# A change to a kernel

A Trainium2 kernel in raw Bass. Each change is traced through the code before it is run; then its result is given, and at the end why.

## The inputs

From the reference program:

~~~python
D_MODEL = 1024
BATCH = 1
SEQ = 256
DEPTH = 2
CHUNK = 64
EPS = 1e-6
NEG_INF = -1e30
MIX_W = D_MODEL
N_HEADS_A = 16
N_KV_A = 2
GROUP_A = N_HEADS_A // N_KV_A
HEAD_DIM_A = MIX_W // N_HEADS_A
WINDOW = 128
WINDOW_CHUNKS = -(-WINDOW // CHUNK)
WIN_KEYS = WINDOW_CHUNKS * CHUNK
N_BUCKETS = 32
MAX_DISTANCE = 128
D_RNN = MIX_W
N_BLOCKS_RG = 8
BLOCK_RG = D_RNN // N_BLOCKS_RG
CONV_W = 4
RG_C = 8.0
N_HEADS_C = 4
DK_C = MIX_W // 2
DV_C = MIX_W
DK_HEAD_C = DK_C // N_HEADS_C
DV_HEAD_C = DV_C // N_HEADS_C
GATE_RANK = 16
GATE_TAU = 16.0
N_BRANCH = 3
D_FF = 2816
N_MOD = 9
IN_SPLITS = (N_HEADS_A * HEAD_DIM_A, N_KV_A * HEAD_DIM_A, N_KV_A * HEAD_DIM_A,
             D_RNN, D_RNN,
             DK_C, DK_C, DV_C, DV_C, GATE_RANK)
IN_WIDTH = sum(IN_SPLITS)
IN_OFFSETS = tuple(int(o) for o in np.cumsum(IN_SPLITS)[:-1])
kernel_name = 'chunk_causal_hybrid_swa_rglru_gla'
~~~

The reference program's inputs, by name, type and shape:

~~~text
x: float32 [1, 256, 1024]
c: float32 [1, 1024]
w_ada: float32 [2, 1024, 9216]
b_ada: float32 [2, 9216]
norm_g: float32 [2, 3, 1024]
w_ff_in: float32 [2, 2, 1024, 5632]
w_ff_out: float32 [2, 2, 2816, 1024]
w_in: float32 [2, 1024, 6416]
qk_norm_g: float32 [2, 2, 64]
attn_sinks: float32 [2, 16]
rel_bias: float32 [32, 16]
conv_w: float32 [2, 4, 1024]
conv_b: float32 [2, 1024]
rg_w: float32 [2, 2, 8, 128, 128]
rg_b: float32 [2, 2, 1024]
rg_lambda: float32 [2, 1024]
gla_wg: float32 [2, 16, 512]
gla_bg: float32 [2, 512]
gla_norm_g: float32 [2, 256]
w_branch: float32 [2, 3, 1024, 1024]
w_gate: float32 [2, 1024, 3072]
b_gate: float32 [2, 3072]
w_out: float32 [2, 1024, 1024]
~~~

## The kernel

This version passes the check below. Parts that the changes do not touch are left out, as marked.

~~~python
from contextlib import ExitStack
import numpy as np
import concourse.bass as bass
from concourse import mybir
F32 = mybir.dt.float32
F32R = mybir.dt.float32r
BF16 = mybir.dt.bfloat16
ACT = mybir.ActivationFunctionType
ALU = mybir.AluOpType
AX = mybir.AxisListType
P = 128
DEPTH = 2
D = 1024
T = 256
C = D // P
FF = 2816
NF = FF // 256
CH = 64
HEADS, HD = 16, 64
# ... lines 20 to 25 left out
NREL = 320
W_Q, W_KV, W_XB, W_GB, W_QC, W_KC, W_VC, W_RC, W_GLR = 0, 1024, 1280, 2304, 3328, 3840, 4352, 5376, 6400
RAW = 4
SPLIT = 3
# ... lines 30 to 32 left out
K_L1, K_L2, K_L3, K_OUT = 35, 51, 67, 83
PAIRS = [(kind, b, j) for b, kind, js in ((1, "gate", (0, 1)), (1, "branch", (0, 1)), (1, "gate", (2, 3)), (1, "branch", (2, 3)),
                                          (2, "gate", (0, 1, 2, 3)), (2, "branch", (0, 1, 2, 3))) for j in js]
# ... lines 36 to 42 stand in the diff
PAIR_HALVES = [0, 1, 1, 1, 0, 1, 1, 1, 0, 1, 1, 1, 0, 1, 1, 1]
# ... lines 44 to 50 stand in the diff
    def did(self, ins):
        ins.then_inc(self.sem, 1)
        self.n += 1
    def wait(self, back=0):
        self.eng.wait_ge(self.sem, self.n - back)
# ... lines 56 to 60 left out
def ada_before(a):
    return a - sum(b < a for b in ADA_DIRECT)
# ... lines 63 to 68 left out
def build(nc, x, c, w_ada, b_ada, norm_g, w_ff_in, w_ff_out, w_in, qk_norm_g, attn_sinks, rel_bias,
# ... lines 70 to 72 left out
    with ctx:
# ... lines 74 to 77 left out
        raw = sb("raw", [RAW, 2048])
        w_hi = sb("w_hi", [SPLIT, 2048], F32R)
        sb("place_low", [48])
        w_lo = sb("w_lo", [SPLIT, 2048], F32R)
        rgw = sb("rgw", [2, 2, P])
        xT = sb("xT", [C, T])
        hf = sb("hf", [C, T])
        sb("place_h", [32])
        h_hi, h_lo = sb("h_hi", [C, T], F32R), sb("h_lo", [C, T], F32R)
# ... lines 87 to 102 left out
        rstd = sb("rstd", [2 * T])
# ... lines 104 to 134 left out
        bias = sb("bias", [HEADS, 192])
        ident, ones, halves = sb("ident", [P]), sb("ones", [P]), sb("halves", [P])
        dup = sb("dup", [2, 2, CH])
        eps, tiny = sb("eps", [1]), sb("tiny", [1])
        par, ph = sb("par", [DEPTH, NPAR]), sb("ph", [DEPTH, NPAR])
        sinks = sb("sinks", [DEPTH, HEADS])
        cond = sb("cond", [C])
        mod = sb("mod", [DEPTH, 72])
        ma, ms = sb("ma", [C]), sb("ms", [C])
# ... lines 144 to 146 left out
        prow = scratch[0:96, 0:512].rearrange("p (l a f) -> p l a f", l=DEPTH, a=2)
        xrow = hf[:, :, :].rearrange("p (m a) t -> p m (a t)", m=2)
        crow = scratch[0:C, 512:640]
        tabl = scratch[0:32, 640:656]
        bkt = scratch[0:32, 704:704 + NREL]
        brel = scratch[0:HEADS, 1024:1024 + NREL]
        lu = scratch[:, 1408:1408 + 6 * DEPTH * C].rearrange("p (n k) -> p n k", n=6)
        rel_scratch = nc.dram_tensor("rel_scratch", (HEADS, 16, NREL), F32, kind="Internal").ap()
        ps = ctx.enter_context(nc.psum_tensor("ps", [P, 8, 512], F32))
        y_psum = ps[:, 4:8, 384:512].rearrange("p (t m) q -> p t m q", t=2)
        loaded = [sem(f"slab_loaded{i}") for i in range(RAW)]
        eps_ready, sc_saved, sqa_ready = sem("eps_ready"), sem("scores_saved"), sem("square_ready")
# ... lines 159 to 165 stand in the diff
         max_ready, exp_ready, p_ready, pT_done, pT_act, pT_dve, pv_done, gel_ready, th_ready,
         gx_ready, ta_ready, a_ready, w_ready, root_ready, thrc_ready, rcs_ready, yhi_ready, y_ready,
         yb_ready, qi_ready, att_done, att_saved, att_masked, ksT_done, ksT_saved, gv_saved, kv_done,
         S_ready, o_done, oscaled, oT_done, masks_clear, yc_ready, gth_ready, br_used, ysp_hi,
# ... lines 170 to 176 stand in the diff
             "max_ready exp_ready p_ready pT_done pT_act pT_dve pv_done gelu_ready tanh_ready "
             "gx_ready ta_ready a_ready w_ready root_ready thrc_ready rcs_ready yhi_ready y_ready "
             "yb_ready qi_ready att_done att_saved att_masked ksT_done ksT_saved gv_saved kv_done "
# ... lines 180 to 198 left out
        def ff_slabs(l, f):
            k = SLABS * l + K_FF[f]
            gate_in = [k] + [k + 2 + 3 * j for j in range(NF - 1)]
            up_in = [k + 1] + [k + 4 + 3 * j for j in range(NF - 2)] + [k + 30]
            down = [k + 3 + 3 * j for j in range(NF - 2)] + [k + 31, k + 32]
            return gate_in, up_in, down
        def ff_ada(l, f):
            first = ADA_BLOCKS * l + (4 if f == 0 else 16)
            return first, (6 if f == 0 or l + 1 < DEPTH else 2)
        def ff_halves(l, f, j):
            first, blocks = ff_ada(l, f)
            return [2 * first + h for h in range(halves_before(FF_HALVES, j), halves_before(FF_HALVES, j + 1))
                    if h < 2 * blocks]
        def ff_closed(l, f, j):
            first, blocks = ff_ada(l, f)
            return [first + m for m in blocks_closed(FF_HALVES, j) if m < blocks]
        def ff_groups(l, f):
            first, blocks = ff_ada(l, f)
# ... lines 217 to 223 left out
        def pair_halves(l, n):
            first = 2 * (ADA_BLOCKS * l + 10)
# ... lines 226 to 245 left out
        def _(sp):
            def load(p, src, to=None, pair=False):
                if p >= RAW:
                    sp.wait_ge(lo_ready, p - RAW + 1)
# ... lines 250 to 256 left out
                for t, f in halves_of:
                    sp.dma_start(t, f).then_inc(loaded[slot], 16)
# ... lines 259 to 262 left out
            def ada(a):
                before = ada_previous(a)
                if before is not None:
                    if before in ADA_DIRECT:
                        sp.wait_ge(ada_done, before // 2 + 1)
                    else:
                        sp.wait_ge(ada_weighed, ada_before(before) + 1)
                l, b, q = a // (2 * ADA_BLOCKS), (a // 2) % ADA_BLOCKS, a % 2
                if a < ADA_START and b > 0:
                    for g in range(2):
                        col = D + 256 * g if b == 1 else D * g + 256 * b
                        sp.dma_start(ada_raw(a)[:, :, 256 * g:256 * g + 256],
                                     ada_v[:, 0, 4 * q:4 * q + 4, col:col + 256]).then_inc(ada_loaded[ada_slot(a)], 16)
                    return
                src = ada_v[:, l, 4 * q:4 * q + 4, b * 512:(b + 1) * 512]
                for h in range(2):
                    sp.dma_start(ada_raw(a)[:, 2 * h:2 * h + 2, :], src[:, 2 * h:2 * h + 2, :]).then_inc(ada_loaded[ada_slot(a)], 16)
            sp.dma_start(crow, c[0, :].rearrange("(r f) -> r f", f=P)).then_inc(c_loaded, 16)
            for m in range(2):
                sp.dma_start(xrow[:, m, :], x[0, m * P:(m + 1) * P, :]).then_inc(x_loaded, 16)
# ... lines 283 to 292 stand in the diff
                def win(col):
                    return in_v[:, l, :, col:col + 256]
                def win_pair(col, width, i):
# ... lines 296 to 301 left out
                def ff(f):
                    gate_in, up_in, down = ff_slabs(l, f)
# ... lines 304 to 348 left out
        def _(pool):
            pool.memset(ident[:, :], 0.0).then_inc(consts_ready, 1)
            pool.memset(ones[:, :], 1.0).then_inc(consts_ready, 1)
# ... lines 352 to 357 stand in the diff
            for n in range(4 * DEPTH):
                if n % 4 == 0:
                    pool.wait_ge(yb_ready, n + 4)
                    for half in range(2):
                        pool.memset(g_attm[64 * half:64 * half + 64, :, 64 - 64 * half:128 - 64 * half], 0.0).then_inc(masks_clear, 1)
# ... lines 363 to 365 left out
                for half in range(2):
                    rows = slice(64 * half, 64 * half + 64)
                    pool.affine_select(out=g_attm[rows, :, rows], in_=g_att[rows], compare_op=ALU.is_ge, fill=0.0,
# ... lines 369 to 371 left out
        def _(pe):
            mm = nc.tensor.matmul
            def slab_tile(p, t, outs, moving, n=C, rows=False, clear=True):
                hi, lo = moving
# ... lines 376 to 383 left out
            def product(p, bank, moving, group=None):
                pe.wait_ge(lo_ready, p + 1)
# ... lines 386 to 390 left out
            def rows_halves(p, bank, norm):
                pe.wait_ge(lo_ready, p + 1)
                w_of = [slab_kn(b, p % SPLIT) for b in (w_hi, w_lo)]
                last = None
                for step in range(C + LAG):
                    if step < C:
                        cc = step
                        pe.wait_ge(hhi_ready, C * norm + cc + 1)
# ... lines 399 to 402 left out
                    if step >= LAG:
                        cc = step - LAG
                        pe.wait_ge(h_ready, C * norm + cc + 1)
# ... lines 406 to 409 left out
            def stage(p, bank, first, end):
                pe.wait_ge(lo_ready, p + 1)
                w_of = [slab_kn(b, p % SPLIT) for b in (w_hi, w_lo)]
                last = None
                for step in range(first, end + 1):
                    if step < end:
                        pe.wait_ge(hhi_ready, step + 1)
                        for t in range(2):
                            for b in range(2):
                                mm(ps[:, bank, t * T:(t + 1) * T], w_of[b][:, step, t * P:(t + 1) * P], h_hi[:, step, :],
                                   start=step == 0 and b == 0 and t == 0, stop=False, skip_group_check=True)
                    if step > first:
                        cc = step - 1
                        pe.wait_ge(h_ready, cc + 1)
                        for t in range(2):
                            last = mm(ps[:, bank, t * T:(t + 1) * T], w_of[0][:, cc, t * P:(t + 1) * P], h_lo[:, cc, :],
                                      start=False, stop=cc == C - 1, skip_group_check=True)
                if end == C:
                    last.then_inc(slab_done, 1)
            def by_chunks(p, bank, moving, pieces_ready, before, per):
                pe.wait_ge(lo_ready, p + 1)
# ... lines 431 to 439 left out
            def ada(b):
                direct = 2 * b + 1 in ADA_DIRECT
                if b >= 2:
                    pe.wait_ge(ada_saved, b - 1)
                if direct:
                    pe.wait_ge(ada_loaded[ada_slot(2 * b + 1)], 32 * (ada_uses(2 * b + 1) + 1))
                pe.wait_ge(ada_weighed, ada_before(2 * b + 2))
                acc = ada_acc[:, b if b < 4 else b % 2, :]
                for t in range(4):
                    to, cols = ps[:, 6 + b % 2, t:t + 1], slice(t * P, (t + 1) * P)
                    if direct:
                        for cc in range(4):
                            mm(to, ada_raw(2 * b + 1)[:, cc, cols], cond[:, 4 + cc:5 + cc], start=cc == 0, stop=False)
                    last = mm(to, acc[:, cols], ones[:, 0:1], start=not direct, stop=True)
                last.then_inc(ada_done, 1)
            def stay_busy(bank, times):
                for _ in range(times):
                    mm(ps[:, bank, :], zw[:, 0:P], zw.unsqueeze(1).broadcast_to((P, 2, T)), start=True, stop=True)
            def ada_group(first, blocks, s=0):
                pe.wait_ge(fold_ready, 4)
                pe.wait_ge(ada_folded, folded_before(first + blocks))
                pe.wait_ge(ada_saved, first)
                mm(ps[:, 7, 0:16 * blocks], fold[:, :], ada_part[:, s:s + blocks, :].rearrange("p b n -> p (b n)"),
                   start=True, stop=True).then_inc(ada_done, blocks)
            pe.wait_ge(consts_ready, 3)
            pe.wait_ge(c_loaded, 16)
            nc.tensor.transpose(ps[:, 5, 0:C], crow, ident[0:C, 0:C]).then_inc(c_turned, 1)
            pe.wait_ge(cond_ready, 1)
            pe.wait_ge(x_loaded, 32)
            for b in range(4):
                for cc in range(2):
                    for m in range(2):
                        last = nc.tensor.transpose(ps[:, b, cc * T + m * P:cc * T + (m + 1) * P],
                                                   xrow[:, m, (2 * b + cc) * P:(2 * b + cc + 1) * P], ident[:, :])
                last.then_inc(x_turned, 1)
            for b in range(4):
                pe.wait_ge(sq_ready, b + 1)
# ... lines 477 to 492 stand in the diff
                    for b in banks:
                        pe.wait_ge(sq_ready, 4 * norm + b + 1)
                        for cc in (2 * b, 2 * b + 1):
                            last = mm(ps[:, 0, 0:T], ones[:, :], hf[:, cc, :], start=cc == 0, stop=cc == C - 1)
                    if banks[-1] == 3:
                        last.then_inc(ss_done, 1)
                def lead(p, first_bank, norm, *banks):
                    pe.wait_ge(lo_ready, p + 1)
                    pe.wait_ge(mlo_ready, norm)
                    for cc in range(C):
                        pe.wait_ge(xlo_ready, C * (norm - 1) + cc + 1)
# ... lines 504 to 511 left out
                def ff(f, q):
                    gate_in, up_in, down = ff_slabs(l, f)
                    norm = 3 * l + q
                    def out_block(p, j, hid, final=False):
                        pe.wait_ge(lo_ready, p + 1)
                        pe.wait_ge(hid_ready, hid)
                        for t in range(C):
                            last = slab_tile(p, t, ps[:, t // 2, (t % 2) * T:(t % 2 + 1) * T],
                                             (hid_h[j % 2], hid_l[j % 2]), n=2, rows=True, clear=j == 0 and t % 2 == 0)
                            if final and t in (1, 3, 5):
                                last.then_inc(bank_done, 1)
                            if final and t in (5, 7) and norm + 1 < 3 * DEPTH:
                                if t == 7:
                                    last.then_inc(slab_done, 1)
                                sums(norm + 1, (t - 5) // 2)
# ... lines 527 to 541 stand in the diff
                        lead(gate_in[0], 4, norm, *((3,) if q == 2 else (2, 3)))
                        lead(up_in[0], 6, norm)
                    for j in range(NF):
                        n = NF * (2 * l + f) + j
                        if j == 0 and norm:
                            pe.wait_ge(lead_scaled, norm)
                            rows_halves(gate_in[1], 4, norm)
                        elif j + 1 < NF:
                            pe.wait_ge(silu_ready, n + 1)
                            product(gate_in[j + 1], 4, (h_hi, h_lo))
# ... lines 552 to 565 left out
                pe.wait_ge(lo_ready, glr + 1)
# ... lines 567 to 572 left out
                pe.wait_ge(rstd_ready, 3 * l + 2)
# ... lines 574 to 587 left out
                def values(n):
                    pe.wait_ge(pT_act, 2 * n + 2)
                    pe.wait_ge(pT_dve, 2 * n + 2)
                    for hh in range(4):
                        t, rows = hh // 2, slice(64 * (hh % 2), 64 * (hh % 2) + 64)
                        v = slice(64 * t, 64 * t + 64)
                        first, second = (ps[rows, 4 + 2 * t + m, 384:512] for m in range(2))
# ... lines 595 to 598 left out
                for i in range(4):
# ... lines 600 to 613 left out
                    if i == 0:
# ... lines 615 to 622 left out
                        mm(ps[:, 6, :], halves[:, :], t512b[:, :], start=True, stop=True).then_inc(kss_done, 1)
# ... lines 624 to 644 left out
                    for hh in range(4):
                        t, rows = hh // 2, slice(64 * (hh % 2), 64 * (hh % 2) + 64)
# ... lines 647 to 666 left out
                def outputs(n):
# ... lines 668 to 670 left out
                    for m in range(2):
                        o = ps[:, 7, m * T:(m + 1) * T]
                        mm(o, g_attm[:, m, :], g_v[:, m, :], start=True, stop=False, skip_group_check=True)
                        for ch in (2 * m, 2 * m + 1):
                            if ch:
                                rows = slice(64 * (ch % 2), 64 * (ch % 2) + 64)
# ... lines 677 to 686 left out
                for i in range(4):
# ... lines 688 to 703 left out
                    pe.wait_ge(lo_ready, vc + 1)
# ... lines 705 to 726 left out
                    for ch in range(4):
                        rows, m = slice(64 * (ch % 2), 64 * (ch % 2) + 64), ch // 2
# ... lines 729 to 737 left out
                    for ch in range(3):
                        rows, m = slice(64 * (ch % 2), 64 * (ch % 2) + 64), ch // 2
# ... lines 740 to 766 left out
            for b in range(4):
                pe.wait_ge(x_ready, 12 * DEPTH + b + 1)
                for m in range(2):
                    for cc in range(2):
                        last = nc.tensor.transpose(ps[:, 4 + b, m * T + cc * P:m * T + (cc + 1) * P],
                                                   xT[:, 2 * b + cc, m * P:(m + 1) * P], ident[:, :])
                last.then_inc(turned_out, 1)
        @block.scalar
        def _(act):
            steps = Steps(act, act_steps)
# ... lines 777 to 805 stand in the diff
            act.wait_ge(eps_ready, 1)
            act.wait_ge(ss_done, 1)
            steps.did(f(rstd[:, 0:T], ps[:, 4, 0:T], ACT.Ln, scale=1.0 / D, bias=eps[:, :]))
# ... lines 809 to 822 stand in the diff
                    act.wait_ge(loaded[p % RAW], 32 * (p // RAW + 1))
                    if p >= SPLIT:
                        act.wait_ge(slab_done, p - SPLIT + 1)
                    if cols is None:
                        f(w_hi[:, p % SPLIT, :], raw[:, p % RAW, :], ACT.Copy).then_inc(hi_ready, 1)
                    else:
                        f(slab_kn(w_hi, p % SPLIT)[:, :, 0:cols], slab_kn(raw, p % RAW)[:, :, 0:cols],
                          ACT.Copy).then_inc(hi_ready, 1)
                def rsqrt(to, sums, n, signal):
                    steps.did(f(to, sums, ACT.Ln, scale=1.0 / n, bias=eps[:, :]))
                    steps.wait()
                    f(to, to, ACT.Exp, scale=-0.5).then_inc(signal, 1)
                def ln_exp():
                    act.preload_act_table_set("natural_log_exp_and_others")
                def shift_column(norm):
                    act.wait_ge(ma_ready, norm)
                    f(xm_hi[:, :, T:T + 2], ms[:, :].unsqueeze(2).broadcast_to((P, C, 2)), ACT.Copy).then_inc(mhi_ready, 1)
                def expand(q, *banks):
                    for b in banks:
                        act.wait_ge(x_ready, 12 * l + 4 * q + b + 1)
                        f(hf[:, 2 * b:2 * b + 2, :], xT[:, 2 * b:2 * b + 2, :], ACT.Square).then_inc(sq_ready, 1)
                        for cc in (2 * b, 2 * b + 1):
                            f(xm_hi[:, cc, 0:T], xT[:, cc, :], ACT.Copy, scale=ma[:, cc:cc + 1]).then_inc(xhi_ready, 1)
                def norm(q, p):
                    ln_exp()
# ... lines 848 to 857 stand in the diff
                                last = f(t512a[:, t * T:(t + 1) * T], t512a[:, t * T:(t + 1) * T], ACT.Silu, bias=lead_bias[:, t:t + 1])
                            last.then_inc(silu_ready, 1)
                        act.wait_ge(hf_ready, C * (3 * l + q) + cc + 1)
                        f(h_hi[:, cc, :], hf[:, cc, :], ACT.Identity, bias=ms[:, cc:cc + 1]).then_inc(hhi_ready, 1)
# ... lines 862 to 873 stand in the diff
                            hi(up_in[0])
                            expand(q, 0, 1, 2, 3)
                        else:
                            shift_column(3 * l + q)
                            hi(gate_in[0])
                            expand(q, 0, 1)
                            hi(up_in[0])
                            expand(q, 2, 3)
                        norm(q, gate_in[1])
                        pieces(q, lead_silu=True)
# ... lines 884 to 888 left out
                    for j in range(NF):
                        n = NF * (2 * l + e) + j
                        if l == 0 and e == 0 and j == 2:
                            act.wait_ge(lam_ready, 1)
                            f(lu[:, 1, :], lu[:, 0, :], ACT.Exp, scale=-1.0).then_inc(lam_exp, 1)
                        if l == 0 and e == 0 and 3 <= j < 7:
                            act.wait_ge(rel_stored, 16)
                            for g in (2 * j - 6, 2 * j - 5):
                                spread = bass.AP(tensor=rel_scratch.tensor, offset=127 - 16 * g,
                                                 ap=[[NREL - 1, 16], [16 * NREL, HEADS], [1, 192]])
                                act.dma_start(bias[16 * g:16 * g + 16, :, :], spread).then_inc(bias_loaded, 16)
# ... lines 900 to 907 left out
                        f(hid_h[j % 2], t512b[:, :].rearrange("p (a t) -> p a t", a=2), ACT.Copy).then_inc(hid_hi_ready, 1)
# ... lines 909 to 914 left out
                def ex(to, signal):
                    steps.wait()
                    f(to, to, ACT.Exp, scale=-0.5).then_inc(signal, 1)
# ... lines 918 to 923 left out
                act.wait_ge(lead_scaled, 3 * l + 1)
                f(kraw[:, :], kraw[:, :], ACT.Identity, bias=lead_bias[:, 0:1]).then_inc(kraw_ready, 1)
                f(glrT, glrT, ACT.Identity, bias=lead_bias[0:16, 2:3]).then_inc(glr_saved, 1)
# ... lines 927 to 948 left out
                def turned_p(n):
                    for hh in range(2):
                        act.wait_ge(pT_done, 4 * n + hh + 1)
                        f(prT[:, hh, :], ps[:, 4 + hh, 0:384], ACT.Copy).then_inc(pT_act, 1)
# ... lines 953 to 962 left out
                for i in range(4):
# ... lines 964 to 1023 left out
                    for t in range(2):
                        for g, to in ((0, thr), (1, thi)):
                            last = f(to[:, t, :], ps[:, 2 - g, t * T:(t + 1) * T], ACT.Tanh, scale=0.5,
                                     bias=ph[:, l, B_RGB + 8 * g + t + i * 2:B_RGB + 8 * g + t + i * 2 + 1])
# ... lines 1028 to 1037 left out
                def gate(p, b, j):
# ... lines 1039 to 1046 left out
                    for t in range(2):
                        col = B_GATE + 8 * b + t + j * 2
                        last = f(to[:, t * T:(t + 1) * T], ps[:, 2 if b == 0 else j % 2, t * T:(t + 1) * T], ACT.Tanh,
                                 scale=0.5, bias=ph[:, l, col:col + 1])
# ... lines 1051 to 1095 left out
                for s, (kind, b, j) in enumerate(PAIRS):
# ... lines 1097 to 1104 left out
                    if (kind, b, j) == ("gate", 2, 0):
                        act.wait_ge(yc_ready, 4 * l + 4)
                        act.wait_ge(slab_done, k0 + K_YC)
                        f(y_hi[:, :, :], rcs, ACT.Copy).then_inc(ysp_hi, 1)
                    if kind == "branch" and b == 2 and j > 0:
                        act.wait_ge(br_used, 12 * l + 8 + j)
                        f(h_hi[:, 2 * j - 2:2 * j, :], merged[:, 2 * j - 2:2 * j, :], ACT.Copy).then_inc(merged_hi, 1)
                act.wait_ge(br_used, 12 * l + 12)
                f(h_hi[:, 6:8, :], merged[:, 6:8, :], ACT.Copy).then_inc(merged_hi, 1)
# ... lines 1114 to 1116 left out
            for b in (1, 3):
                act.wait_ge(turned_out, b + 1)
                f(xrow[:, :, b * T:(b + 1) * T], ps[:, 4 + b, :].rearrange("p (m n) -> p m n", m=2), ACT.Copy).then_inc(out_copied, 1)
        @block.vector
        def _(dve):
            steps = Steps(dve, dve_steps)
            tt, ts, stt, cp = (nc.vector.tensor_tensor, nc.vector.tensor_scalar,
# ... lines 1124 to 1133 left out
            dve.wait_ge(consts_ready, 3)
# ... lines 1135 to 1137 left out
            def weigh(a, stage=None):
                b, q = a // 2, a % 2
                dve.wait_ge(ada_loaded[ada_slot(a)], 32 * (ada_uses(a) + 1))
                if q == 0 and b >= 4:
                    dve.wait_ge(ada_done, b - 1 if stage is None else stage)
                acc, w = ada_acc[:, b if b < 4 else b % 2, :], ada_raw(a)
                for cc in range(4):
                    by = cond[:, 4 * q + cc:4 * q + cc + 1]
                    if q == 0 and cc == 0:
                        ins = ts(acc, w[:, cc, :], by, None, ALU.mult)
                    else:
                        if cc == 0:
                            dve.wait_ge(ada_weighed, ada_before(a))
                        else:
                            steps.wait()
                        ins = stt(acc, w[:, cc, :], by, acc, ALU.mult, ALU.add)
                    if cc < 3:
                        steps.did(ins)
                ins.then_inc(ada_weighed, 1)
            def fold_block(a, first):
                b = a // 2
                dve.wait_ge(ada_weighed, ada_before(a + 1))
                if b != first:
                    dve.wait_ge(ada_folded, folded_before(b))
                steps.did(nc.vector.transpose(ada_turned, ada_acc[:, b % 2, :]))
                if b == first:
                    dve.wait_ge(ada_done, first)
                steps.wait()
                nc.vector.tensor_reduce(ada_part[:, b - first, :], ada_turned.rearrange("p (n k) -> p n k", k=32), AX.X,
                                        ALU.add).then_inc(ada_folded, 1)
            def ada_columns(first, blocks):
                dve.wait_ge(ada_done, first + blocks)
                columns = mod[:, :, :].rearrange("p l n -> p (l n)")
                for q in range(4):
                    rows = slice(32 * q, 32 * q + 32)
                    last = cp(columns[rows, 4 * first:4 * first + 4 * blocks],
                              ps[rows, 7, 0:16 * blocks].rearrange("p (n q) -> p n q", q=4)[:, :, q])
                last.then_inc(ada_saved, blocks)
            def ada(b):
                dve.wait_ge(ada_done, b + 1)
                if 0 < b < ADA_START // 2:
                    pairs = mod[:, 0, 0:2 * C].rearrange("p (v k) -> p v k", v=2)
                    if b == 1:
                        cp(pairs[:, 1, 0:4], ps[:, 7, 0:4]).then_inc(ada_saved, 1)
                    else:
                        cp(pairs[:, :, 2 * b:2 * b + 2],
                           ps[:, 6 + b % 2, 0:4].rearrange("p (v k) -> p v k", v=2)).then_inc(ada_saved, 1)
                    return
# ... lines 1186 to 1192 stand in the diff
                tt(lv[0], lv[3], lam, ALU.max).then_inc(lam_ready, 1)
            def lam_after():
                dve.wait_ge(lam_exp, 1)
                steps.did(ts(lv[2], lv[1], 2.0, None, ALU.add))
# ... lines 1197 to 1199 left out
                steps.did(tt(lv[1], lv[1], lv[4], ALU.mult))
                steps.wait()
                steps.did(tt(lv[2], lv[1], lv[1], ALU.mult))
# ... lines 1203 to 1210 left out
            def lam_product():
                steps.wait()
                steps.did(stt(lv[4], lv[4], 2.0, lv[1], ALU.mult, ALU.mult))
                steps.did(ts(lv[5], lv[3], 0.0, None, ALU.max))
                steps.wait()
                steps.did(tt(lv[5], lv[4], lv[5], ALU.add))
                steps.wait()
                steps.did(ts(hcs[:, :], lu[:, 5, :], -4.0, None, ALU.mult))
                steps.did(ts(hcn[:, :], lu[:, 5, :], 4.0, None, ALU.mult))
            steps.did(nc.vector.tensor_reduce(quarter, ident[:, :].rearrange("p (b r) -> p r b", r=32), AX.X, ALU.add))
            steps.wait()
            for q in range(4):
# ... lines 1223 to 1231 stand in the diff
                def lo(p, cols=None):
                    dve.wait_ge(hi_ready, p + 1)
                    if cols is not None:
                        tt(slab_kn(w_lo, p % SPLIT)[:, :, 0:cols], slab_kn(raw, p % RAW)[:, :, 0:cols],
                           slab_kn(w_hi, p % SPLIT)[:, :, 0:cols].bitcast(F32), ALU.subtract).then_inc(lo_ready, 1)
                        return
                    tt(w_lo[:, p % SPLIT, :], raw[:, p % RAW, :], w_hi[:, p % SPLIT, :].bitcast(F32),
                       ALU.subtract).then_inc(lo_ready, 1)
                def b_ada_of(v):
                    return par[:, l, B_ADA + v * C:B_ADA + (v + 1) * C]
                def modulation(norm):
# ... lines 1243 to 1247 left out
                    stt(ma[:, :], ma[:, :], 1.0, par[:, m, B_NORM + q * C:B_NORM + (q + 1) * C], ALU.add,
                        ALU.mult).then_inc(ma_ready, 1)
                    dve.wait_ge(mhi_ready, norm)
                    tt(xm_lo[:, :, T:T + 2], ms[:, :].unsqueeze(2).broadcast_to((P, C, 2)), xm_hi[:, :, T:T + 2].bitcast(F32), ALU.subtract).then_inc(mlo_ready, 1)
                def expand_low(norm, *banks):
                    for b in banks:
                        for cc in (2 * b, 2 * b + 1):
                            dve.wait_ge(xhi_ready, C * (norm - 1) + cc + 1)
                            stt(xm_lo[:, cc, 0:T], xT[:, cc, :], ma[:, cc:cc + 1], xm_hi[:, cc, 0:T].bitcast(F32),
                                ALU.mult, ALU.subtract).then_inc(xlo_ready, 1)
                def opening_stage(first, end):
                    dve.wait_ge(par_ready, 1)
                    for to, v in ((ms, 0), (ma, C)):
# ... lines 1261 to 1278 stand in the diff
                        if step == 3 and q != 1 and (l or q):
                            gate_in = ff_slabs(l, q // 2)[0]
                            dve.wait_ge(slab_done, gate_in[0] + 1)
                            cp(lead_bias[:, 0:2], ps[:, 4:6, T])
                            tt(t512a[:, :].rearrange("p (a t) -> p a t", a=2), ps[:, 4:6, 0:T],
                               rstd[:, 0:T].unsqueeze(1).broadcast_to((P, 2, T)), ALU.mult).then_inc(lead_scaled, 1)
                        if step < C:
                            cc = step
                            stt(hf[:, cc, :], xT[:, cc, :], ma[:, cc:cc + 1], rstd[:, 0:T], ALU.mult,
                                ALU.mult).then_inc(hf_ready, 1)
                        if step > 1:
                            cc = step - 2
                            dve.wait_ge(hhi_ready, C * (3 * l + q) + cc + 1)
                            stt(h_lo[:, cc, :], hf[:, cc, :], ms[:, cc:cc + 1], h_hi[:, cc, :].bitcast(F32),
                                ALU.add, ALU.subtract).then_inc(h_ready, 1)
# ... lines 1294 to 1299 left out
                def residual(b, done, count):
                    dve.wait_ge(done, count)
                    for cc in (2 * b, 2 * b + 1):
                        last = stt(xT[:, cc, :], ps[:, b, (cc % 2) * T:(cc % 2 + 1) * T], gcol[:, cc:cc + 1],
                                   xT[:, cc, :], ALU.mult, ALU.add)
                    last.then_inc(x_ready, 1)
                def ff(e, q):
                    gate_in, up_in, down = ff_slabs(l, e)
                    following = 3 * l + q + 1
                    if l or e:
# ... lines 1310 to 1321 stand in the diff
                        weigh(7)
# ... lines 1323 to 1328 stand in the diff
                        if l == 0 and e == 0:
                            if j == 1:
# ... lines 1331 to 1349 left out
                        dve.wait_ge(slab_done, up_in[j] + 1)
                        if j:
                            dve.wait_ge(hid_ready, n)
                        if j == 0 and (l or e):
# ... lines 1354 to 1357 left out
                            for t in range(2):
                                half = slice(t * T, (t + 1) * T)
                                last = stt(t512b[:, half], t512b[:, half], lead_bias[:, 2 + t:3 + t], t512a[:, half], ALU.add, ALU.mult)
                            last.then_inc(hid_made, 1)
                        else:
                            tt(t512b[:, :], t512a[:, :], ps[:, 5, :], ALU.mult).then_inc(hid_made, 1)
# ... lines 1364 to 1366 left out
                        tt(hid_l[j % 2], t512b[:, :].rearrange("p (a t) -> p a t", a=2), hid_h[j % 2].bitcast(F32),
                           ALU.subtract).then_inc(hid_ready, 1)
# ... lines 1369 to 1408 left out
                tt(glrT, ps[0:16, 6, 0:T], rstd[0:16, 0:T], ALU.mult).then_inc(lead_scaled, 1)
                steps.wait()
                ts(vrow, vrow, lead_bias[:, 1:2], None, ALU.add).then_inc(vrow_saved, 1)
# ... lines 1412 to 1625 left out
                first, blocks = pair_group(l)
# ... lines 1627 to 1671 left out
~~~

## The check

Each version is built for the chip and then run in the instruction-level simulator with its race detector on. The run must end, and the outputs must be finite and agree with the reference within bounds. A version can fail by a data race, a semaphore race, a deadlock, NaN or inf, wrong values, a read of memory that it has not written, or a refusal by the build. The simulator fills memory that was never written with NaN and refuses most reads of bytes that still belong to an earlier tile. The race detector takes semaphore waits and drains, with what follows from them, as order. Queue order serves between TensorE's matmuls and transposes, except in the row-tile case below; on another engine it does not order a compute instruction's write after an earlier compute instruction's read, whatever the distance. It also counts as data races, when nothing orders them, two engines on one PSUM bank and 32-partition quadrant, reads included; two matmuls from different row tiles of one tiling mode into one bank and quadrant; and two Pool instructions in which different Q7 cores both read or both write the same 16 partitions, the cores being counted from each operand's start partition. A wait on an engine's compute instruction covers its earlier compute instructions. Most reads of SBUF or PSUM bytes last written under another tensor's name are refused, padding included.

## Change 1, to the kernel above

~~~diff
--- before.py
+++ after.py
@@ -36,7 +36,7 @@
 K_YC = K_L3 + PAIRS.index(("gate", 2, 0))
 ADA_BLOCKS = 18
 ADA_START = 8
-ADA_DIRECT = (5,)
+ADA_DIRECT = ()
 STAGES = ((0, 4), (4, 6), (6, 8))
 FF_HALVES = [0, 2, 2, 1, 1, 1, 1, 2, 2, 0, 0]
 LAG = 2
@@ -44,7 +44,7 @@
 B_ADA, B_NORM, B_CONVW, B_CONVB, B_RGB, B_LAM, B_GBG, B_GNG, B_GATE, B_QG, B_KG = (
     0, 72, 96, 128, 136, 152, 160, 164, 166, 190, 191)
 NPAR = 192
-PARAM_LOADS = 12 * DEPTH + 2
+PARAM_LOADS = 12
 class Steps:
     def __init__(self, eng, sem):
         self.eng, self.sem, self.n = eng, sem, 0
@@ -159,7 +159,7 @@
         ada_loaded = [sem(f"ada_loaded{i}") for i in range(4)]
         (slab_done, bank_done, hi_ready, lo_ready, ada_weighed, ada_done, ada_saved, act_steps, dve_steps, x_ready,
          sq_ready, ss_done, rstd_ready, hf_ready, hhi_ready, h_ready, silu_ready, hid_made, hid_hi_ready, hid_ready,
-         consts_ready, bias_masked, fold_ready, ada_folded, ma_ready, mhi_ready, mlo_ready, xhi_ready, xlo_ready, lead_scaled, c_loaded, small_loaded, x_loaded, c_turned, turned, x_turned, par_ready, lam_ready, lam_exp,
+         consts_ready, bias_masked, fold_ready, ada_folded, ma_ready, mhi_ready, mlo_ready, xhi_ready, xlo_ready, lead_scaled, c_loaded, first_loaded, small_loaded, ma_opened, x_loaded, c_turned, turned, x_turned, par_ready, lam_ready, lam_exp,
          cond_ready, rel_saved, rel_stored, bias_loaded, rgw_loaded, rg_done, wg_loaded, alpha_done, kraw_ready, glr_saved,
          v_saved, vrow_saved, v_turned, dup_done, ksq_ready, kss_done, krs_ready, kk_ready, z_ready, l1_ready, cum_ready,
          e_ready, qsq_ready, qss_done, qrs_ready, qn_ready, xcp_ready, xc_ready, scores_done,
@@ -170,7 +170,7 @@
          ysp_ready, merged_hi, merged_split, turned_out, out_copied, out_turned, stored) = (sem(n) for n in (
              "slab_done bank_done hi_ready lo_ready ada_weighed ada_done ada_saved act_steps dve_steps x_ready "
              "sq_ready ss_done rstd_ready hf_ready hhi_ready h_ready silu_ready hid_made hid_hi_ready hid_ready "
-             "consts_ready bias_masked fold_ready ada_folded ma_ready mhi_ready mlo_ready xhi_ready xlo_ready lead_scaled c_loaded small_loaded x_loaded c_turned turned x_turned par_ready lam_ready lam_exp "
+             "consts_ready bias_masked fold_ready ada_folded ma_ready mhi_ready mlo_ready xhi_ready xlo_ready lead_scaled c_loaded first_loaded small_loaded ma_opened x_loaded c_turned turned x_turned par_ready lam_ready lam_exp "
              "cond_ready rel_saved rel_stored bias_loaded rgw_loaded rg_done wg_loaded alpha_done kraw_ready glr_saved "
              "v_saved vrow_saved v_turned dup_done ksq_ready kss_done krs_ready kk_ready z_ready l1_ready cum_ready "
              "e_ready qsq_ready qss_done qrs_ready qn_ready xcp_ready xc_ready scores_done "
@@ -283,10 +283,8 @@
             for a in range(4):
                 ada(a)
             load(0, ffi_v[:, 0, 0, :, FF:FF + 256])
-            for a in (4, 5):
-                ada(a)
             load(1, ffi_v[:, 0, 0, :, 0:256])
-            for a in (6, 7):
+            for a in range(4, ADA_START):
                 ada(a)
             for l in range(DEPTH):
                 k0 = SLABS * l
@@ -352,6 +350,9 @@
             pool.wait_ge(consts_ready, 2)
             pool.affine_select(out=ident[:, :], in_=ident[:, :], compare_op=ALU.not_equal, fill=1.0,
                                base=0, pattern=[[-1, P]], channel_multiplier=1).then_inc(consts_ready, 1)
+            for p in range(2):
+                pool.wait_ge(hi_ready, p + 1)
+                pool.tensor_tensor(w_lo[:, p, :], raw[:, p, :], w_hi[:, p, :].bitcast(F32), ALU.subtract).then_inc(lo_ready, 1)
             pool.wait_ge(bias_loaded, 128)
             pool.memset(bias[0:64, :, 128:192], NEG).then_inc(bias_masked, 1)
             pool.memset(bias[64:128, :, 0:64], NEG).then_inc(bias_masked, 1)
@@ -477,16 +478,19 @@
                 for cc in (2 * b, 2 * b + 1):
                     last = mm(ps[:, 4, 0:T], ones[:, :], hf[:, cc, :], start=cc == 0, stop=cc == C - 1)
             last.then_inc(ss_done, 1)
-            pe.wait_ge(small_loaded, 16 * PARAM_LOADS)
-            for a in range(2):
-                for l in range(DEPTH):
+            def parameters(l):
+                for a in range(2):
                     k = 2 * l + a
                     last = nc.tensor.transpose(ps[:, 3, k * 96:k * 96 + 96], prow[:, l, a, :], ident[0:96, 0:96])
-            last.then_inc(turned, 1)
-            mm(ps[0:HEADS, 5, 16:16 + NREL], tabl, bkt, start=True, stop=True).then_inc(turned, 1)
+                last.then_inc(turned, 1)
+            pe.wait_ge(first_loaded, 16 * PARAM_LOADS)
+            parameters(0)
             ada(0)
             ada(1)
-            stay_busy(0, 6)
+            pe.wait_ge(small_loaded, 16 * (PARAM_LOADS + 2))
+            parameters(1)
+            mm(ps[0:HEADS, 5, 16:16 + NREL], tabl, bkt, start=True, stop=True).then_inc(turned, 1)
+            stay_busy(0, 8)
             for l in range(DEPTH):
                 k0 = SLABS * l
                 def sums(norm, *banks):
@@ -527,15 +531,17 @@
                         if not final or norm + 1 == 3 * DEPTH:
                             last.then_inc(slab_done, 1)
                     if norm == 0:
-                        pe.wait_ge(par_ready, 2)
                         pe.wait_ge(rstd_ready, 1)
                         stage(gate_in[0], 4, *STAGES[0])
+                        pe.wait_ge(par_ready, 3)
+                        pe.wait_ge(rel_saved, 1)
+                        stage(up_in[0], 5, *STAGES[0])
                         ada(2)
-                        stage(up_in[0], 5, *STAGES[0])
+                        stay_busy(0, 10)
                         for p, bank in ((gate_in[0], 4), (up_in[0], 5)):
                             stage(p, bank, *STAGES[1])
                         ada(3)
-                        stay_busy(0, 3)
+                        stay_busy(0, 8)
                         for p, bank in ((gate_in[0], 4), (up_in[0], 5)):
                             stage(p, bank, *STAGES[2])
                     else:
@@ -777,29 +783,29 @@
             f = nc.scalar.activation
             act.wait_ge(c_turned, 1)
             f(cond[:, :], ps[:, 5, 0:C], ACT.Silu).then_inc(cond_ready, 1)
-            def rows(l, a, r0, src, n):
-                act.dma_start(prow[r0:r0 + n, l, a, :], src.rearrange("(r f) -> r f", f=P)).then_inc(small_loaded, 16)
-            def parameters(l):
-                rows(l, 0, B_ADA, b_ada[l], 72)
-                rows(l, 0, B_NORM, norm_g[l].rearrange("a d -> (a d)"), 24)
-                rows(l, 1, B_CONVW - 96, conv_w[l].rearrange("a d -> (a d)"), 32)
-                rows(l, 1, B_CONVB - 96, conv_b[l], 8)
-                rows(l, 1, B_RGB - 96, rg_b[l].rearrange("a d -> (a d)"), 16)
-                rows(l, 1, B_LAM - 96, rg_lambda[l], 8)
-                rows(l, 1, B_GBG - 96, gla_bg[l], 4)
-                rows(l, 1, B_GNG - 96, gla_norm_g[l], 2)
-                rows(l, 1, B_GATE - 96, b_gate[l], 24)
+            def rows(l, a, r0, src, n, signal):
+                act.dma_start(prow[r0:r0 + n, l, a, :], src.rearrange("(r f) -> r f", f=P)).then_inc(signal, 16)
+            def parameters(l, signal):
+                rows(l, 0, B_ADA, b_ada[l], 72, signal)
+                rows(l, 0, B_NORM, norm_g[l].rearrange("a d -> (a d)"), 24, signal)
+                rows(l, 1, B_CONVW - 96, conv_w[l].rearrange("a d -> (a d)"), 32, signal)
+                rows(l, 1, B_CONVB - 96, conv_b[l], 8, signal)
+                rows(l, 1, B_RGB - 96, rg_b[l].rearrange("a d -> (a d)"), 16, signal)
+                rows(l, 1, B_LAM - 96, rg_lambda[l], 8, signal)
+                rows(l, 1, B_GBG - 96, gla_bg[l], 4, signal)
+                rows(l, 1, B_GNG - 96, gla_norm_g[l], 2, signal)
+                rows(l, 1, B_GATE - 96, b_gate[l], 24, signal)
                 for half in range(2):
-                    act.dma_start(prow[94:96, l, 1, half * HD:(half + 1) * HD], qk_norm_g[l, :, :]).then_inc(small_loaded, 16)
-                act.dma_start(sinks[:, l, :], attn_sinks[l:l + 1, :].broadcast_to((P, HEADS))).then_inc(small_loaded, 16)
-            parameters(0)
+                    act.dma_start(prow[94:96, l, 1, half * HD:(half + 1) * HD], qk_norm_g[l, :, :]).then_inc(signal, 16)
+                act.dma_start(sinks[:, l, :], attn_sinks[l:l + 1, :].broadcast_to((P, HEADS))).then_inc(signal, 16)
+            parameters(0, first_loaded)
             for b in range(4):
                 act.wait_ge(x_turned, b + 1)
                 f(xT[:, 2 * b:2 * b + 2, :].rearrange("p a t -> p (a t)"), ps[:, b, :], ACT.Copy).then_inc(x_ready, 1)
             for b in range(4):
                 act.wait_ge(x_ready, b + 1)
                 f(hf[:, 2 * b:2 * b + 2, :], xT[:, 2 * b:2 * b + 2, :], ACT.Square).then_inc(sq_ready, 1)
-            parameters(1)
+            parameters(1, small_loaded)
             act.dma_start(tabl, rel_bias[:, :]).then_inc(small_loaded, 16)
             act.dma_start(bkt, buckets[:, :]).then_inc(small_loaded, 16)
             act.preload_act_table_set("natural_log_exp_and_others")
@@ -809,14 +815,8 @@
             steps.wait()
             f(rstd[:, 0:T], rstd[:, 0:T], ACT.Exp, scale=-0.5).then_inc(rstd_ready, 1)
             act.wait_ge(turned, 1)
-            f(par[:, :, :].rearrange("p l n -> p (l n)"), ps[:, 3, 0:DEPTH * NPAR], ACT.Copy).then_inc(par_ready, 1)
-            act.wait_ge(loaded[0], 32)
-            f(w_hi[:, 0, :], raw[:, 0, :], ACT.Copy).then_inc(hi_ready, 1)
-            f(ph[:, :, :].rearrange("p l n -> p (l n)"), ps[:, 3, 0:DEPTH * NPAR], ACT.Copy, scale=0.5).then_inc(par_ready, 1)
-            act.wait_ge(turned, 2)
-            f(brel, ps[0:HEADS, 5, 16:16 + NREL], ACT.Copy).then_inc(rel_saved, 1)
-            act.wait_ge(rel_saved, 1)
-            act.dma_start(rel_scratch[:, :, :], brel.unsqueeze(1).broadcast_to((HEADS, 16, NREL))).then_inc(rel_stored, 16)
+            f(par[:, 0, :], ps[:, 3, 0:NPAR], ACT.Copy).then_inc(par_ready, 1)
+            act.preload_act_table_set("silu_and_others")
             for l in range(DEPTH):
                 k0 = SLABS * l
                 def hi(p, cols=None):
@@ -848,10 +848,16 @@
                     hi(p)
                     act.wait_ge(ss_done, 3 * l + q + 1)
                     rsqrt(rstd[:, 0:T], ps[:, 0, 0:T], D, rstd_ready)
-                def pieces(q, lead_silu=False, chunks=(0, C)):
+                def opening_pieces(s):
+                    act.wait_ge(ma_opened, s + 1)
+                    for cc in range(*STAGES[s]):
+                        act.wait_ge(hf_ready, cc + 1)
+                        f(h_hi[:, cc, :], hf[:, cc, :], ACT.Identity, scale=ma[:, cc:cc + 1],
+                          bias=ms[:, cc:cc + 1]).then_inc(hhi_ready, 1)
+                def pieces(q, lead_silu=False):
                     if lead_silu:
                         act.preload_act_table_set("silu_and_others")
-                    for cc in range(*chunks):
+                    for cc in range(C):
                         if lead_silu and cc == 5:
                             act.wait_ge(lead_scaled, 3 * l + q)
                             for t in range(2):
@@ -862,12 +868,18 @@
                 def ff(e, q):
                     gate_in, up_in, down = ff_slabs(l, e)
                     if l == 0 and e == 0:
-                        act.preload_act_table_set("silu_and_others")
-                        pieces(q, chunks=STAGES[0])
+                        hi(gate_in[0])
                         hi(up_in[0])
-                        pieces(q, chunks=STAGES[1])
+                        opening_pieces(0)
+                        act.wait_ge(turned, 3)
+                        f(par[:, 1, :], ps[:, 3, NPAR:2 * NPAR], ACT.Copy).then_inc(par_ready, 1)
+                        f(ph[:, :, :].rearrange("p l n -> p (l n)"), ps[:, 3, 0:DEPTH * NPAR], ACT.Copy, scale=0.5).then_inc(par_ready, 1)
+                        f(brel, ps[0:HEADS, 5, 16:16 + NREL], ACT.Copy).then_inc(rel_saved, 1)
+                        act.wait_ge(rel_saved, 1)
+                        act.dma_start(rel_scratch[:, :, :], brel.unsqueeze(1).broadcast_to((HEADS, 16, NREL))).then_inc(rel_stored, 16)
+                        opening_pieces(1)
                         hi(gate_in[1])
-                        pieces(q, chunks=STAGES[2])
+                        opening_pieces(2)
                     else:
                         if e == 0:
                             hi(gate_in[0])
@@ -1186,7 +1198,7 @@
                 at = 4 * (b % ADA_BLOCKS)
                 cp(mod[:, b // ADA_BLOCKS, at:at + 4], ps[:, 6 + b % 2, 0:4]).then_inc(ada_saved, 1)
             def lam_before():
-                dve.wait_ge(par_ready, 1)
+                dve.wait_ge(par_ready, 2)
                 lam = par[:, :, B_LAM:B_LAM + C]
                 steps.did(ts(lv[3], lam, -1.0, None, ALU.mult))
                 steps.wait()
@@ -1223,9 +1235,17 @@
                 cp(fold[:, 32 * q:32 * q + 32], quarter).then_inc(fold_ready, 1)
             lv = [lu[:, n, :].rearrange("p (l c) -> p l c", l=DEPTH) for n in range(6)]
             dve.wait_ge(cond_ready, 1)
-            for a in range(4):
+            def rooted(*banks):
+                dve.wait_ge(rstd_ready, 1)
+                for b in banks:
+                    tt(hf[:, 2 * b:2 * b + 2, :], xT[:, 2 * b:2 * b + 2, :], rstd[:, 0:T].unsqueeze(1).broadcast_to((P, 2, T)),
+                       ALU.mult).then_inc(hf_ready, 2)
+            for a in range(3):
                 weigh(a)
+            rooted(0, 1)
+            weigh(3)
             ada(0)
+            rooted(2, 3)
             ada(1)
             for l in range(DEPTH):
                 k0 = SLABS * l
@@ -1261,18 +1281,13 @@
                         steps.did(tt(to[:, first:end], mod[:, 0, v + first:v + end], par[:, 0, B_ADA + v + first:B_ADA + v + end],
                                      ALU.add))
                     steps.wait()
-                    steps.did(stt(ma[:, first:end], ma[:, first:end], 1.0, par[:, 0, B_NORM + first:B_NORM + end], ALU.add, ALU.mult))
-                    steps.wait()
-                    dve.wait_ge(rstd_ready, 1)
-                    for step in range(first, end + 2):
-                        if step < end:
-                            stt(hf[:, step, :], xT[:, step, :], ma[:, step:step + 1], rstd[:, 0:T], ALU.mult,
-                                ALU.mult).then_inc(hf_ready, 1)
-                        if step > first + 1:
-                            cc = step - 2
-                            dve.wait_ge(hhi_ready, cc + 1)
-                            stt(h_lo[:, cc, :], hf[:, cc, :], ms[:, cc:cc + 1], h_hi[:, cc, :].bitcast(F32),
-                                ALU.add, ALU.subtract).then_inc(h_ready, 1)
+                    stt(ma[:, first:end], ma[:, first:end], 1.0, par[:, 0, B_NORM + first:B_NORM + end], ALU.add,
+                        ALU.mult).then_inc(ma_opened, 1)
+                    for cc in range(first, end):
+                        dve.wait_ge(hhi_ready, cc + 1)
+                        steps.did(ts(hf[:, cc, :], hf[:, cc, :], ma[:, cc:cc + 1], ms[:, cc:cc + 1], ALU.mult, ALU.add))
+                        steps.wait()
+                        tt(h_lo[:, cc, :], hf[:, cc, :], h_hi[:, cc, :].bitcast(F32), ALU.subtract).then_inc(h_ready, 1)
                 def norm(q):
                     dve.wait_ge(rstd_ready, 3 * l + q + 1)
                     for step in range(C + 2):
@@ -1310,12 +1325,10 @@
                         lo(gate_in[1])
                         norm(q)
                     else:
-                        lo(gate_in[0])
                         dve.wait_ge(ada_saved, 2)
                         opening_stage(*STAGES[0])
-                        weigh(4)
-                        lo(up_in[0])
-                        weigh(6)
+                        for a in (4, 5, 6):
+                            weigh(a)
                         ada(2)
                         dve.wait_ge(ada_saved, 3)
                         opening_stage(*STAGES[1])
@@ -1323,6 +1336,7 @@
                         ada(3)
                         dve.wait_ge(ada_saved, 4)
                         opening_stage(*STAGES[2])
+                        dve.wait_ge(lo_ready, 2)
                         lo(gate_in[1])
                     for j in range(NF):
                         n = NF * (2 * l + e) + j
~~~

### Trace

1. Hunks in order.
 - `ADA_DIRECT` goes from `(5,)` to `()`: it steers `ada_before` and PE `ada`.
 - `PARAM_LOADS` goes from 26 to 12.
 - New semaphores `first_loaded` and `ma_opened`, in both the tuple and the name string.
 - SP: slab 1 is loaded before ada halves 4 to 7.
 - Pool: `w_lo` for slabs 0 and 1, incrementing `lo_ready`.
 - PE: the transposes into bank 3 split into `parameters(0)` and `parameters(1)`, with `ada(0)` and `ada(1)` between them; `turned` now reaches 3.
 - PE opening: waits for `par_ready` 3 and `rel_saved` 1, a new order, and more `stay_busy` on bank 0.
 - ACT: parameter loads signal two semaphores; the copy of bank 3 into `par` splits by layer; the `ph` and `brel` copies move into `ff`.
 - ACT: `opening_pieces` applies scale `ma` and bias `ms`.
 - DVE: `lam_before` waits for `par_ready` 2; `rooted` fills `hf`; `opening_stage` is rewritten; `lo(0)` and `lo(1)` are removed.

2. Load counts. Nine `rows` calls, two `qk_norm_g` halves and one `sinks` load make 12 per layer. `first_loaded` reaches 192, which matches `16 * PARAM_LOADS`. `small_loaded` gets 12 plus `tabl` plus `bkt`, 14 in all, so 224, matching `16 * (PARAM_LOADS + 2)`. Both counts close.

3. Direct ada removed. With an empty tuple, `ada_before(a)` is `a`. PE `ada(0)` waits for `ada_weighed` 2, `ada(1)` for 4, `ada(2)` for 6, `ada(3)` for 8. DVE now weighs 4, 5 and 6 in the opening, and `weigh(7)` is visible there, so half 5 is covered. In `weigh(5)`, `q` is 1, so it waits for `ada_weighed` 5, met by `weigh(4)`. For `acc`, blocks below 4 each have their own slot, so no reuse arises.

4. Pool low parts. The operands `raw`, `w_hi` and `w_lo` are all SBUF, which Pool may use. Each instruction waits for `hi_ready` p + 1, and ACT's `hi` waits for `loaded`, so `raw` is written. Both Pool instructions use all 128 partitions at equal start partitions and touch different slots, p = 0 and 1, so no core reads another core's output. DVE waits for `lo_ready` 2 before `lo(gate_in[1])`, which keeps the third increment after Pool's. No two engines race to the same count here.

5. Does the opening deadlock? ACT finishes Exp (`rstd_ready` 1), needs `turned` 1, then performs `hi(0)`, `hi(1)`, and `opening_pieces(0)` needs `ma_opened` 1. DVE gives that after `par_ready` 1 and `ada_saved` 2. `ada(0)` and `ada(1)` on PE need four weighs; `weigh(3)` follows `rooted(0, 1)`, which needs only `rstd_ready` 1, and that rests on `ss_done`, issued by PE earlier. ACT then needs `turned` 3: `parameters(0)`, `parameters(1)` and the `tabl` matmul give 1, 2 and 3. PE reaches `pe.wait_ge(par_ready, 3)` after `stage(gate_in[0], ...)`, which needs `hhi_ready` 4 and `h_ready` 4; both come from work that precedes ACT's `turned` 3 wait or follows such work on DVE. No cycle shows.

6. `hf` and `rooted`. `rooted` overwrites `hf` while PE had read the squares. It waits for `rstd_ready` 1, which follows `ss_done` 1, so those reads are over. ACT's squares are older still. Each call adds 2 per bank, four banks give 8, and `act.wait_ge(hf_ready, cc + 1)` for the last cc needs 8.

7. `opening_stage`. For cc = 0, DVE waits for `hhi_ready` 1 before overwriting `hf[:, 0, :]`, so ACT's read of it is complete. The `ma` column that the `ts` reads was written by the `stt` that incremented `ma_opened`; ACT waited for that before `hhi_ready`, so the order reaches DVE through ACT. `steps.did` and `steps.wait` stand between the `ts` and the `tt` that reads its result. A middle trip, cc = 4, and the last, cc = 7, have the same shape under `ma_opened` 2 and 3. This closes.

8. Banks 4 and 5. ACT's Ln reads bank 4; `stage(gate_in[0], 4, ...)` waits for `rstd_ready` 1, which covers it. Bank 5 holds the `tabl` product at columns 16 to 335; `stage(up_in[0], 5, ...)` waits for `rel_saved` 1, given by the `brel` copy that reads it. Both new PE waits serve that. Bank 0's earlier reader, the `xT` copy, is covered because `sq_ready` follows `x_ready`.

9. Bank 3 gets the same question: which reader and which writer meet there? PE writes `ps[:, 3, 0:192]` in `parameters(0)`. Its earlier reader, the `xT` copy with b = 3, precedes `x_ready` 4 and `sq_ready` 4, which PE has waited for. ACT then runs `act.wait_ge(turned, 1)` and `f(par[:, 0, :], ps[:, 3, 0:NPAR], ACT.Copy).then_inc(par_ready, 1)`, a read of bank 3 on all 128 partitions. PE meanwhile continues to `parameters(1)`, which transposes into `ps[:, 3, 192:384]`: the same bank, 128 partitions, all four quadrants.

10. What holds `parameters(1)` behind that copy? Between the two blocks PE waits as follows. `ada(0)`: `ada_weighed` 2. `ada(1)`: `ada_weighed` 4. Neither has b >= 2, so no `ada_saved` wait is made. Then `small_loaded` 224. The 14 DMAs behind `small_loaded` are issued by ACT before its Ln, so before the copy; their completion says nothing of it. `ada_weighed` 4 comes from `weigh(3)`, which follows `rooted(0, 1)` on DVE and so implies `rstd_ready` 1. That increment belongs to the Exp, the instruction just ahead of the copy, and an ACT instruction's completion covers earlier ones only. DVE's first wait on `par_ready` is in `opening_stage`, after `weigh(3)`. PE's own first wait on `par_ready` is the 3 after `stage(gate_in[0], ...)`, long after `parameters(1)`.

11. Could the reverse order hold instead, the copy waiting for `parameters(1)`? The copy waits for `turned` 1, which `parameters(0)` alone meets. So neither direction is ordered. The Trainium skill's PSUM page states that a TensorE write and a ScalarE read in one bank and quadrant collide even at disjoint columns, and asks for guarding by bank and quadrant. Before the change, one `turned` increment after all four transposes kept PE out of bank 3 during the copies. Here the columns differ but the bank does not.

12. The later copies fare better: `par[:, 1, :]` and `ph` read bank 3 after `turned` 3, and PE waits for `par_ready` 3 afterwards. `lam_before` with `par_ready` 2 covers both layers of `par`, since ACT increments in order.

13. Weighing up. Counts, the Pool subtraction, `hf` reuse and the opening's progress all close. The one open pair is ACT's layer 0 copy out of bank 3 against PE's layer 1 transposes into bank 3, unordered on every schedule by the semaphores printed, and no line of that stretch is left out. An actual time overlap is not needed for a detector that takes only waits and drains as order. The forecast is a data race of the PSUM bank kind.

Verdict before the run: it fails with a data race (chance of passing: 5 in 100).

### Result

The version failed with a data race.

~~~text
PsumBankConflict: PSUM bank conflict (core 0): PE WRITE(ps) and the earlier Activation READ(ps) both use PSUM bank 3, partitions 0-31, and nothing orders them: the earlier instruction is Activation instruction #38 and engine PE is only synchronized with Activation instructions through #37.
Prior Instruction I-14118 : ACT Activation wait:S[turned]>=1 out=[dt.float32@par_set:[[384, 128], [1, 192]]] in=[dt.float32@ps_set+1536:[[4096, 128], [1, 192]], 0, 1, 0] func=ActivationFunctionType.Copy  update:S[par_ready]++1
Current Instruction I-1093 :  PE Matmult wait:S[small_loaded]>=224 out=[dt.float32@ps_set+1728:[[4096, 128], [1, 96]]] in=[dt.float32@ident_set:[[128, 96], [1, 96]], dt.float32@scratch_set+256:[[4864, 96], [1, 128]]] start_tensor_calc=True stop_tensor_calc=True is_transpose=True tile_size=(128, 128) tile_position=(0, 0) 
~~~

## Trying a fix

Steps 9 to 11 found this fault. PE's `Matmult` waiting for `small_loaded` 224 opens `parameters(1)`; Activation #38 is the `par[:, 0, :]` copy, and PE is ordered only through #37. PE must wait for `par_ready` 1 before writing bank 3 again.

~~~diff
--- before.py
+++ after.py
@@ -489,4 +489,5 @@
             ada(1)
             pe.wait_ge(small_loaded, 16 * (PARAM_LOADS + 2))
+            pe.wait_ge(par_ready, 1)
             parameters(1)
             mm(ps[0:HEADS, 5, 16:16 + NREL], tabl, bkt, start=True, stop=True).then_inc(turned, 1)
~~~

The copy gives `par_ready` 1 on completion, so its read of bank 3 ends before the transposes of layer 1. It needs only `turned` 1, which PE has already issued, and nothing from `parameters(1)`, so no cycle arises. No count changes. The later copies stay behind `turned` 3. What remains is a second fault hidden by the first, perhaps a left-out reader of `ph` or `sinks` that relied on the old counts; the printed lines show none. Chance of passing: 85 in 100.

The patched version passed the check.

The pass confirms that `pe.wait_ge(par_ready, 1)` orders the layer 0 copy before the layer 1 transposes, and that no second fault shows in the simulator; the patched version was not run on a chip. The patch cures the fault. It gives up any overlap of that copy with `parameters(1)`, and keeps the early layer 0 parameters. Layer 1 could go to bank 2 instead, with its reads moved.

## Why change 1 failed

The rule, in the check and in the Trainium skill's PSUM page, goes by bank and 32-partition quadrant: two engines need an order there even where their columns differ. Before the change, the first `turned` increment came after all four transposes, and PE wrote nothing more to bank 3 until it had waited for `par_ready` 2.

A chip whose accesses overlap would raise `PSUM_COLLISION` and may corrupt the read.

The trace in hindsight. Steps 9 to 11 decided the forecast, and their finding holds: they name bank 3, the layer 0 copy and the layer 1 transposes. Step 8's "Both new PE waits serve that" is loose: `par_ready` 3 is given before the `brel` copy, so only `rel_saved` 1 covers bank 5, while `par_ready` 3 covers bank 3. Step 11 is incomplete on the old protection: `turned` put ACT after the transposes, while `par_ready` 2 held PE's opening stages.

The patched version passed with the Pool subtraction, `rooted`, `opening_stage` and the load counts unchanged, so the doubts closed in steps 2 to 8 are settled for the simulator, though no run tested those hunks alone.

To carry over. When a batch of TensorE writes to one PSUM bank is split so that a reader on another engine starts after the first part, check that the later part waits for that read, or goes to another bank or to 32-partition quadrants that the read does not touch. Different columns of the same bank and quadrant are not enough.
